# A change to a kernel

A Trainium2 kernel in Tile. Each change is traced through the code before it is run; then its result is given, and at the end why.

## The inputs

From the reference program:

~~~python
D_MODEL = 1024
BATCH = 1
SEQ = 512
DEPTH = 1
GRID_W = 64
CTX_LEN = 256
EPS = 1e-6
N_MOD = 6
HG_HEADS = 8
HG_DK = 128
HG_DV = 128
HG_WIDTH = HG_HEADS * HG_DK
HG_CHUNK = 32
CONV_WIDTH = D_MODEL
CONV_K = 3
N_HEADS = 16
N_KV_HEADS = 4
HEAD_DIM = 64
GQA_GROUP = N_HEADS // N_KV_HEADS
ATTN_WIDTH = N_HEADS * HEAD_DIM
KV_WIDTH = N_KV_HEADS * HEAD_DIM
Q_BLOCK = 128
ROPE_THETA = 10000.0
ATTN_SCALE = HEAD_DIM ** -0.5
N_BRANCHES = 3
IN_SPLITS = (HG_WIDTH,) * 5 + (CONV_WIDTH,) * 3 + (ATTN_WIDTH, KV_WIDTH, KV_WIDTH) + (D_MODEL,) * N_BRANCHES
IN_WIDTH = 5 * HG_WIDTH + 3 * CONV_WIDTH + ATTN_WIDTH + 2 * KV_WIDTH + N_BRANCHES * D_MODEL
N_EXPERTS = 16
EXPERT_FF = 1024
CAPACITY_FACTOR = 2
CHUNK = 64
MIX_WIDTH = D_MODEL
POOL_WIDTH = MIX_WIDTH // 2
POOL_WINDOWS = (2, 4, 8, 16)
POOL_GROUPS = len(POOL_WINDOWS)
POOL_GROUP_DIM = POOL_WIDTH // POOL_GROUPS
DN_WIDTH = MIX_WIDTH - POOL_WIDTH
DN_HEADS = 4
DN_HEAD_DIM = DN_WIDTH // DN_HEADS
CONV_K_2 = 4
def setup_inputs(seed=0):
    out = dict(first_inputs(seed))
    for name, value in second_inputs(seed + 1).items():
        if name != "x":
            out[name + "_2"] = value
    return out
def setup_inputs(seed=0):
    import zlib
    import numpy as np
    out = dict(_drawn_inputs(seed))
    spreads = {}
    factors = {'ctx': 6.029,
     'c_ctx': 2.868,
     'hg_norm_g': 4.095,
     'q_norm_g': 8.0,
     'k_norm_g': 8.0,
     'dt_bias_2': 64.0,
     'dn_out_norm_g_2': 4.206,
     'norm_xattn_g_2': 8.0,
     'mem_norm_g_2': 8.0,
     'a_log_2': 8.0,
     'norm_mlp_g_2': 6.505}
    for name, (base, spread) in spreads.items():
        noise = np.random.default_rng([zlib.crc32(name.encode()), seed]).standard_normal(out[name].shape)
        drawn = base * np.exp(spread * noise) if base else spread * noise
        out[name] = jnp.asarray(drawn.astype(out[name].dtype))
    for name, factor in factors.items():
        out[name] = (out[name] * factor).astype(out[name].dtype)
    return out
~~~

## The kernel

This version passes the check below. Parts that the changes do not touch are left out, as marked.

~~~python
import numpy as np
import concourse.bass as bass
import concourse.tile as tile
from concourse import mybir
FT = mybir.dt.float32
FR = mybir.dt.float32r
U8 = mybir.dt.uint8
AF = mybir.ActivationFunctionType
OP = mybir.AluOpType
AX = mybir.AxisListType
PSUM = bass.MemoryType.PSUM
D = 1024
KK = 8
S = 512
C = 256
T = S + C
EPS = 1e-6
PRIO = 200
FILLQ = (8,) * 8 + (0, 0)
NO = 1
LATE = 6
QD = 2
KEYS = 3
MODS = ((8, 11), (11, 14), (14, 17), (17, 24))
MU = 2
MG = 2
SOL = ((0, 8, 5, 1), (2, 9, 7, 3), (4, 6, 10, 11))
XB = 1
RB = 1
XQ = 1
VS = 0
HQ, HF, HB, HI, HG = 0, 1024, 2048, 3072, 4096
P5, P6, P7 = 5120, 6144, 7168
AQ, AK, AV = 8192, 9216, 9472
GATES = (9728, 10752, 11776)
# ... lines 36 to 62 left out
class Net:
    def __init__(self, tc, I, out, dbg=None):
        self.tc, self.nc, self.I, self.out, self.dbg = tc, tc.nc, I, out, dbg or {}
        self.ahead, self.loaded, self.neven, self.nodd = [], {}, 0, 0
    def dump(self, name, src):
        if name in self.dbg:
            self.nc.gpsimd.dma_start(self.dbg[name], src)
    def wload(self, src, c0, n=256, k0=0):
        w = self.wp.tile([128, KK, 256], FT, name="raw", tag="raw", bufs=3)
        self.nc.sync.dma_start(w[:, :, :n], src.rearrange("(kk p) n -> p kk n", p=128)[:, k0:k0 + KK, c0:c0 + n])
        if self.ahead:
            a = self.ahead.pop(0)
            self.loaded[a] = self.eload(*a)
        return w
    def wload2(self, src, c0, c1):
        w = self.wp.tile([128, KK, 256], FT, name="raw", tag="raw", bufs=3)
        v = src.rearrange("(kk p) n -> p kk n", p=128)
        self.nc.sync.dma_start(w[:, :, :128], v[:, :, c0:c0 + 128])
        self.nc.sync.dma_start(w[:, :, 128:], v[:, :, c1:c1 + 128])
        return w
    def wsplit(self, raw, n=256):
        nc = self.nc
        wh = self.wp.tile([128, KK, 256], FR, name="wh", tag="wh", bufs=2)
        wl = self.wp.tile([128, KK, 256], FR, name="wl", tag="wl", bufs=2)
        with self.tc.high_priority(offset=PRIO):
            for a in (0, 4):
                nc.scalar.copy(wh[:, a:a + 4, :n], raw[:, a:a + 4, :n])
                nc.vector.tensor_sub(wl[:, a:a + 4, :n], raw[:, a:a + 4, :n], wh[:, a:a + 4, :n].bitcast(FT))
        return wh, wl
    def lin_f(self, *args, **kw):
        for _ in self.lin_steps(*args, **kw):
            pass
    def lin_steps(self, ps, w, c0, x, t0, n, m=128):
        (wh, wl), (xh, xl) = w, x
        for k in range(KK):
            a, b = wh[:, k, c0:c0 + m], wl[:, k, c0:c0 + m]
            xa, xb = xh[k][:, t0:t0 + n], xl[k][:, t0:t0 + n]
            self.nc.tensor.matmul(ps, a, xa, start=k == 0, stop=False)
            self.nc.tensor.matmul(ps, a, xb, start=False, stop=False)
            self.nc.tensor.matmul(ps, b, xa, start=False, stop=k == KK - 1)
            yield
    def lin_f2(self, w, x, halves=False):
        ps = [self.lin() for a in range(2)]
        for t0 in (0, 256) if halves else (0,):
            n = 256 if halves else S
            for a in range(2):
                self.lin_f(ps[a][:, t0:t0 + n], w, 128 * a, x, t0, n)
        return ps
    def lin_n(self, ps, w, c0, x, t0, n, start=True, stop=True):
        (wh, wl), (xh, xl) = w, x
        for k in range(KK):
            a, b = wh[:, k, c0:c0 + n], wl[:, k, c0:c0 + n]
            xa, xb = xh[k][:, t0:t0 + 128], xl[k][:, t0:t0 + 128]
            self.nc.tensor.matmul(ps, xa, a, start=start and k == 0, stop=False)
            self.nc.tensor.matmul(ps, xa, b, start=False, stop=False)
            self.nc.tensor.matmul(ps, xb, a, start=False, stop=stop and k == KK - 1)
    def lin(self, name="lin"):
        return self.pp.tile([128, 512], FT, name=name, tag="lin", bufs=self.nlin)
    def rstd(self, ss, n, dst):
        nc = self.nc
        nc.scalar.activation(dst, ss, AF.Ln, bias=self.eps, scale=1.0 / n)
        nc.scalar.activation(dst, dst, AF.Exp, scale=-0.5)
    def log_sigmoid(self, dst, z, tmp):
        nc = self.nc
        nc.scalar.activation(tmp, z, AF.Abs)
        nc.scalar.activation(tmp, tmp, AF.Exp, scale=-1.0)
        nc.scalar.activation(tmp, tmp, AF.Ln, bias=self.one[:tmp.shape[0]])
        nc.vector.scalar_tensor_tensor(dst, z, 0.0, tmp, op0=OP.min, op1=OP.subtract)
    def constants(self):
        nc, tc, I = self.nc, self.tc, self.I
        with tc.high_priority():
            nc.scalar.preload_act_table_set("natural_log_exp_and_others")
        self.cp = tc.alloc_tile_pool(name="consts", bufs=1, side="left")
        cp = self.cp
        self.pa = cp.tile([128, 112], FT, name="pa")
        nc.gpsimd.dma_start(self.pa, I["cols_a"])
        self.kc = cp.tile([128, 466], FT, name="kc")
        nc.gpsimd.dma_start(self.kc, I["kc"])
        self.lvm = cp.tile([128, 7, 128], U8, name="lvm")
        self.ident = self.kc[:, :128]
        self.identr = cp.tile([128, 128], FR, name="identr")
        nc.vector.tensor_copy(self.identr, self.ident)
        self.ones = cp.tile([128, 128], FT, name="ones")
        nc.vector.memset(self.ones, 1.0)
        self.one = self.ones[:, 0:1]
        self.epst = cp.tile([128, 1], FT, name="epst")
        nc.vector.memset(self.epst, EPS)
        self.eps = self.epst[:, 0:1]
        self.mhalf = cp.tile([128, 1], FT, name="mhalf")
        nc.vector.memset(self.mhalf, -0.5)
        self.qkg = cp.tile([128, 2, 64], FT, name="qkg")
        nc.gpsimd.dma_start(self.qkg.rearrange("p a b -> p (a b)"),
                            bass.AP(tensor=I["qkg"].tensor, offset=I["qkg"].offset, ap=[[0, 128], [1, 128]]))
        self.pc = cp.tile([128, 101], FT, name="pc")
        self.lnd = cp.tile([128, 1], FT, name="lnd")
        nc.vector.memset(self.lnd, float(-0.5 * np.log(128.0)))
        self.rope = self.kc[:, 130:386].rearrange("p (a t i) -> p a t i", a=2, t=4)
        self.mod = cp.tile([128, 48, 2], FT, name="mod")
        self.ab = cp.tile([128, 8, 8], FT, name="ab")
        self.a2 = cp.tile([128, 8], FT, name="a2")
        self.lg0 = cp.tile([128, 16], FT, name="lg0")
        self.ssq = cp.tile([128, 4, 4], FT, name="ssq")
        self.wp = tc.alloc_tile_pool(name="weights", bufs=1, side="left")
    def mask_u8(self, dst, src):
        p = self.tc.alloc_tile_pool(name="maskp", bufs=1, side="left", reuse_waits="tile")
        t = p.tile(list(dst.shape), FT, name="maskf")
        self.nc.gpsimd.dma_start(t, src)
        self.nc.vector.tensor_copy(dst, t)
        p.release()
    def mod_start(self):
        nc, cp = self.nc, self.cp
        cc = self.pa[:, PC:PC + 16]
        t = cp.tile([128, 16], FT, name="ct")
        s = cp.tile([128, 16], FT, name="cs")
        self.log_sigmoid(s, cc, t)
        nc.scalar.activation(s, s, AF.Exp)
        self.cst = cp.tile([128, KK, 32], FT, name="cst")
        nc.vector.memset(self.cst, 0.0)
        nc.vector.tensor_mul(self.cst[:, :, 0], s[:, :8], cc[:, :8])
        nc.vector.tensor_mul(self.cst[:, :, 1], s[:, 8:], cc[:, 8:])
    def mod_cols(self, gs):
        nc = self.nc
        for g in gs:
# ... lines 186 to 190 left out
            part = self.ap.tile([128, 256], FT, name="mpart", tag="mpart", bufs=2)
            nc.scalar.copy(part, ps[:, :256])
            pt = self.pp.tile([128, 2, 128], FT, name="mcols", tag="tp", bufs=2)
# ... lines 194 to 197 left out
            nc.vector.tensor_add(self.mod[:, j], self.mod[:, j],
                                 self.pa[:, PAB + 2 * g:PAB + 2 * g + 2, None].to_broadcast([128, 2, 2]))
    def pow_rstd(self, dst, ss, n, sub=None):
        nc = self.nc
        nc.vector.tensor_scalar(dst, ss, 1.0 / n, EPS, op0=OP.mult, op1=OP.add)
        nc.gpsimd.tensor_tensor(dst, dst, self.mhalf[:, :1].to_broadcast(list(dst.shape)), op=OP.pow)
    def norm_in(self):
        nc, I = self.nc, self.I
        sp = self.ap
        xn = []
        src = [I["ctx"][0, 128 * t:128 * t + 128] for t in range(2)] + [I["x"][0, 128 * t:128 * t + 128] for t in range(4)]
        for t in range(6):
            x = sp.tile([128, D], FT, name=f"xn{t}")
            nc.sync.dma_start(x, src[t])
            xn.append(x)
        ss = sp.tile([128, 8], FT, name="ss")
        sq = sp.tile([128, D], FT, name="sqj")
        for t in range(6):
            nc.scalar.activation(sq, xn[t], AF.Square, accum_out=ss[:, t:t + 1])
            if t % 2:
                self.pow_rstd(ss[:, t - 1:t + 1], ss[:, t - 1:t + 1], D)
# ... lines 219 to 221 left out
    def norm_in2(self, xn, ks):
        nc, sp = self.nc, self.ap
        one = self.ab
        a, b = ks[0], ks[-1] + 1
        for q in range(2):
            nc.vector.scalar_tensor_tensor(one[:, 2 * q, a:b], self.mod[:, 8 + a:8 + b, q], 1.0, self.pa[:, PN1 + a:PN1 + b],
                                           op0=OP.add, op1=OP.mult)
            nc.vector.tensor_copy(one[:, 2 * q + 1, a:b], self.mod[:, a:b, q])
        for k in ks:
            pl = self.pp.tile([128, 512], FT, name="plat", tag="lvl", bufs=2)
# ... lines 232 to 235 left out
            for ps, n, q, (hh, hl) in ((pc[:, :C], C, 2, self.hc), (pl, S, 0, self.hx)):
                f = sp.tile([128, S], FT, name="hf", bufs=4)[:, :n]
                if q:
                    nc.scalar.activation(f, ps, AF.Identity, scale=one[:, q, k:k + 1], bias=one[:, q + 1, k:k + 1])
                else:
                    nc.vector.tensor_scalar(f, ps, one[:, q, k:k + 1], one[:, q + 1, k:k + 1], op0=OP.mult, op1=OP.add)
                nc.scalar.copy(hh[k], f)
                nc.vector.tensor_sub(hl[k], f, hh[k].bitcast(FT))
    def hgrn(self):
        nc, sp, W = self.nc, self.ap, self.I["w_in"][0]
        for hd in range(8):
            if hd % 2 == 0:
                v = sp.tile([128, 6, 256], FT, name="v", bufs=2)
# ... lines 249 to 256 left out
            if hd % 2:
                self.mod_cols(range(*MODS[hd // 2]))
        self.dump("aT", self.aT)
    def hgrn_head(self, hd, v):
        nc, sp, W = self.nc, self.ap, self.I["w_in"][0]
        q = sp.tile([128, S], FT, name="q", bufs=2)
        g = sp.tile([128, S], FT, name="g", bufs=2)
        Qf = sp.tile([128, 2 * T + 128], FT, name="Q", bufs=2)
        z = Qf[:, :2 * T]
        Q = z.rearrange("p (d t) -> p d t", d=2)
        Ff = sp.tile([128, 2 * T + 2], FT, name="F", bufs=1)
        F = Ff[:, :2 * T]
        Rf = sp.tile([128, 2 * S + 128], FT, name="R", bufs=2)
        R = Rf[:, :2 * S].rearrange("p (d t) -> p d t", d=2)
        wa = self.wsplit(self.wload2(W, HQ + 128 * hd, HF + 128 * hd))
        wb = self.wsplit(self.wload2(W, HB + 128 * hd, HG + 128 * hd))
        def zlin(d, w, c0):
            ps = self.lin()
            self.lin_f(ps[:, :C], w, c0, self.hc, 0, C)
            nc.scalar.copy(Q[:, d, :C], ps[:, :C])
            ps = self.lin()
            self.lin_f(ps, w, c0, self.hx, 0, S)
            nc.scalar.copy(Q[:, d, C:], ps)
        zlin(0, wa, 128)
        zlin(1, wb, 0)
        ps = self.lin()
        self.lin_f(ps, wa, 0, self.hx, 0, S)
        nc.scalar.copy(q, ps)
        ps = self.lin()
# ... lines 286 to 289 left out
        if hd == 0:
            km = sp.tile([128, 896], FT, name="km", tag="SA")
            nc.gpsimd.dma_start(km, self.I["km"])
            nc.vector.tensor_copy(self.lvm.rearrange("p a b -> p (a b)"), km)
        nc.scalar.activation(F, F, AF.Exp)
        nc.scalar.activation(z, z, AF.Exp)
        nc.vector.tensor_mul(R, F.rearrange("p (d t) -> p d t", d=2)[:, ::-1, C:], q[:, None, :].to_broadcast([128, 2, S]))
        AT = sp.tile([128, 4, 128], FT, name="AT", bufs=2)
        ks = sp.tile([128, S], FT, name="ks", tag="ln", bufs=1)
        nc.vector.tensor_add(ks, Q[:, 0, C:], Q[:, 1, C:])
        ps = self.pp.tile([128, 4, 128], FT, name="dps", tag="lvl", bufs=2)
        for c in range(4):
            nc.tensor.matmul(ps[:, c], ks[:, 128 * c:128 * c + 128], q[:, 128 * c:128 * c + 128], start=True, stop=True)
        nc.scalar.copy(AT, ps)
        tot, L = Ff, T
        def zigzag(x, n, m):
            v = x[:, :2 * (n + m)].rearrange("p (h y) -> p h y", h=2)[:, :, :n]
            return v.rearrange("p h (b x) -> p b h x", x=2 * m)[:, :, :, :m]
        for lv in range(7):
            m = 1 << lv
            nb = T // (2 * m)
            ps = self.pp.tile([128, 4, 128], FT, name="lps", tag="lvl", bufs=2)
            X, Y = zigzag(Qf, T, m), zigzag(Rf, S, m)
            n4 = 64 // m
            Xc = sp.tile([128, 4, 128], FT, name="Xc", bufs=2)
            nc.scalar.copy(Xc.rearrange("p c i -> p (c i)").rearrange("p (b h x) -> p b h x", h=2, x=m), X[:, C // (2 * m):])
            for c in range(4):
                nc.tensor.matmul(ps[:, c].rearrange("p (b h x) -> p b h x", h=2, x=m), Xc[:, c], Y[:, c * n4:(c + 1) * n4],
                                 start=True, stop=True)
            tx = tot[:, 1:1 + 2 * (L - 1)].rearrange("p (h y) -> p h y", h=2)[:, :, ::2].rearrange("p h b -> p b h")
            ty = tot[:, :2 * (L + 1)].rearrange("p (h y) -> p h y", h=2)[:, ::-1, C // m:L:2].rearrange("p h b -> p b h")
            nc.vector.tensor_mul(Y, Y, ty[:, :, :, None].to_broadcast([128, S // (2 * m), 2, m]))
            nc.vector.tensor_mul(X, X, tx[:, :, :, None].to_broadcast([128, nb, 2, m]))
            nc.vector.copy_predicated(AT, self.lvm[:, lv, None, :].to_broadcast([128, 4, 128]), ps)
            nt = sp.tile([128, 2 * nb + 2], FT, name=f"tot{lv}", bufs=1)
            tv = tot[:, :2 * L].rearrange("p (x two) -> p two x", two=2)
            nc.vector.tensor_mul(nt[:, :2 * nb], tv[:, 0], tv[:, 1])
            tot, L = nt, nb
        SA = sp.tile([128, 2, 5, 128], FT, name="SA", bufs=1)
        for d in range(2):
            order = [0, 1, 2, 3, 4] if d == 0 else [1, 0, 5, 4, 3]
            kT = sp.tile([128, 5, 128], FT, name="kT", bufs=2)
            for j0, j1 in ((0, 4), (4, 5)):
                ps = self.pp.tile([128, 4, 128], FT, name="ktp", tag="tp", bufs=2)
# ... lines 334 to 336 left out
            for j0, j1 in ((0, 4), (4, 5)):
                ps = self.pp.tile([128, 4, 128], FT, name="ups", tag="tp", bufs=2)
                for j in range(j0, j1):
                    nc.tensor.matmul(ps[:, j - j0], kT[:, j], v[:, order[j]], start=True, stop=True)
                for j in range(j0, j1):
                    if j == 0:
# ... lines 343 to 347 left out
        o = self.pp.tile([128, 4, 128], FT, name="ops", tag="o", bufs=1)
        for c in range(4):
            t = slice(128 * c, 128 * c + 128)
            nc.tensor.matmul(o[:, c], v[:, 2 + c], AT[:, c], start=True, stop=False)
            nc.tensor.matmul(o[:, c], SA[:, 0, 1 + c], R[:, 1, t], start=False, stop=False)
            nc.tensor.matmul(o[:, c], SA[:, 1, 4 - c], R[:, 0, t], start=False, stop=True)
        o2 = o.rearrange("p c i -> p (c i)")
        os = sp.tile([128, S], FT, name="os", bufs=1)
        sq = sp.tile([128, S], FT, name="sq", bufs=1)
        nc.scalar.copy(os, o2)
        nc.scalar.activation(sq, o2, AF.Square)
        ms = self.pp.tile([128, 512], FT, name="ms", tag="lvl", bufs=2)
        nc.tensor.matmul(ms, self.ones, sq, start=True, stop=True)
        ln = sp.tile([128, S], FT, name="ln", bufs=1)
        self.log_sigmoid(sq, g, ln)
        nc.scalar.activation(ln, ms, AF.Ln, bias=self.eps, scale=1.0 / 128)
        nc.vector.scalar_tensor_tensor(sq, ln, -0.5, sq, op0=OP.mult, op1=OP.add)
        nc.scalar.activation(sq, sq, AF.Exp)
        nc.vector.tensor_mul(sq, sq, g)
        nc.vector.scalar_tensor_tensor(self.aT[:, hd], os, self.pa[:, PHG + hd:PHG + hd + 1], sq, op0=OP.mult, op1=OP.mult)
    def split(self, h, l, src):
        self.nc.scalar.copy(h, src)
        self.nc.vector.tensor_sub(l, src, h.bitcast(FT))
    def branch_tiles(self):
        self.br = [[self.mp.tile([128, S], FR, name=f"br{p}{k}", tag=f"br{p}{k}") for k in range(KK)] for p in "hl"]
    def sigmoid(self, dst, z, tmp):
        self.log_sigmoid(dst, z, tmp)
        self.nc.scalar.activation(dst, dst, AF.Exp)
    def gates(self, gate):
        self.sig = []
        for g in range(4):
            if g % 2 == 0:
                sg = self.ew0.tile([128, 2, 1024], FT, name="sig", tag="ew0", bufs=2).rearrange("p a (b n) -> p (a b) n", b=2)
# ... lines 381 to 388 left out
    def merge(self, gate, wproj, first):
        nc = self.nc
        mp = self.tc.alloc_tile_pool(name="sgp", bufs=1, side="left", reuse_waits="tile")
        for g in range(4):
# ... lines 393 to 399 left out
            for a in range(2 - len(sg)):
                ps = self.lin()
                self.lin_f(ps, w, 128 * a, self.hx, 0, S)
                s = mp.tile([128, S], FT, name="sig", bufs=3)
                tmp = mp.tile([128, S], FT, name="sigt", bufs=2)
# ... lines 405 to 413 left out
            for a in range(2):
# ... lines 415 to 420 left out
                else:
                    nc.vector.tensor_mul(sg[a], ps, sg[a])
                    nc.gpsimd.tensor_add(y, y, sg[a])
        mp.release()
    def conv(self):
        nc, sp, W = self.nc, self.ap, self.I["w_in"][0]
        for g in range(4):
            w6 = self.wsplit(self.wload(W, P6 + 256 * g))
            p6 = []
            for a in range(2):
                ps = self.lin()
                self.lin_f(ps, w6, 128 * a, self.hx, 0, S)
                t = sp.tile([128, S], FT, name="p6", bufs=2)
# ... lines 434 to 437 left out
            for a in range(2):
# ... lines 439 to 442 left out
                u = sp.tile([128, S + 2], FT, name="u", bufs=2)
                nc.gpsimd.memset(u[:, 0:1], 0.0)
                nc.gpsimd.memset(u[:, S + 1:S + 2], 0.0)
                nc.vector.tensor_mul(u[:, 1:S + 1], ps, p6[a])
                y = sp.tile([128, S], FT, name="cy", bufs=2)
# ... lines 448 to 458 left out
    def rope_tables(self, w):
        nc = self.nc
        self.tab = self.qp.tile([128, 2, 4, 64], FT, name="tab")
        sc = 1.0 if w else 0.125
        ge = self.qkg[:, w].rearrange("p (i two) -> p two i", two=2)
        c, s = [self.tab[:, a].rearrange("p t (i two) -> p t two i", two=2) for a in range(2)]
        for e in range(2):
            g = ge[:, e, None, :].to_broadcast([128, 4, 32])
            nc.vector.scalar_tensor_tensor(c[:, :, e], self.rope[:, 0], sc, g, op0=OP.mult, op1=OP.mult)
            nc.vector.scalar_tensor_tensor(s[:, :, 1 - e], self.rope[:, 1], -sc if e else sc, g, op0=OP.mult, op1=OP.mult)
    def qk_stats(self, ps):
        nc, sp = self.nc, self.qp
        sq = sp.tile([128, 8, 64], FT, name="nsq", bufs=2)
        ss = sp.tile([128, 8], FT, name="nss", bufs=2)
        nc.scalar.activation(sq, ps.rearrange("p (h d) -> p h d", h=8), AF.Square)
        nc.vector.reduce_sum(ss, sq, axis=AX.X)
        self.pow_rstd(ss, ss, 64)
        return ss, sq
    def qk_norm(self, dst, ps, stats, which, t):
        nc = self.nc
        ss, sq = stats
        flat = dst.rearrange("p t (h d) -> p (t h) d", h=4)
        nc.vector.tensor_mul(flat, ps.rearrange("p (h d) -> p h d", h=8), ss[:, :, None].to_broadcast([128, 8, 64]))
        if t is None:
            nc.vector.tensor_mul(flat, flat, self.qkg[:, which, None, :].to_broadcast([128, 8, 64]))
            return
        tab = lambda a: self.tab[:, a, t:t + 2, None, :].to_broadcast([128, 2, 4, 64])
        four = lambda x: x.rearrange("p (t h) d -> p t h d", t=2)
        pair = lambda x: x.rearrange("p t h (i two) -> p t h i two", two=2)
        nc.vector.tensor_mul(pair(four(sq)), pair(four(flat))[:, :, :, :, ::-1], pair(tab(1)))
        nc.vector.tensor_mul(four(flat), four(flat), tab(0))
        nc.vector.tensor_add(flat, flat, sq)
    def attn_kv(self):
        nc, W = self.nc, self.I["w_in"][0]
        self.rope_tables(1)
        self.kn = self.kvp.tile([128, 6, 256], FT, name="kn")
        self.vn = self.kvp.tile([128, 6, 256], FT, name="vn")
# ... lines 496 to 505 left out
    def attn_keys(self, g):
        nc, sp = self.nc, self.ap
        kg = self.kn[:, :, None, 64 * g:64 * g + 64].to_broadcast([128, 6, 2, 64])
        kd = [sp.tile([128, 6, 2, 64], FR, name="kd", tag="P", bufs=4) for p in range(2)]
        nc.scalar.copy(kd[0], kg)
        nc.vector.tensor_sub(kd[1], kg, kd[0].bitcast(FT))
        kT = []
        for p in range(2):
            t_ = (self.ap2 if g % 2 else self.ap).tile([128, 768], FR, name=f"kT{p}")
            for a, b in ((0, 4), (4, 6)):
                ps = self.pp.tile([128, 4, 128], FR, name="ktp", tag="tp", bufs=self.ntp)
# ... lines 517 to 521 left out
    def attn_queries(self):
        nc, sp, W = self.nc, self.qp, self.I["w_in"][0]
        self.rope_tables(0)
        self.qT, st = [], {}
        for i in range(10):
            if i < 8:
                g, t2 = divmod(i, 2)
                if t2 == 0:
                    w = self.wsplit(self.wload(W, AQ + 256 * g))
                    self.qT.append([self.mp.tile([128, S], FR, name="qT", tag=f"br{p}{k}") for k in (2 * g, 2 * g + 1) for p in "hl"])
# ... lines 532 to 536 left out
            if 1 <= i < 9:
                ps, stats = st[i - 1]
                qn = sp.tile([128, 2, 256], FT, name="qn", bufs=2)
                self.qk_norm(qn, ps, stats, 0, 2 * ((i - 1) % 2))
                qd = st[i - 1] = sp.tile([128, 8, 2, 64], FR, name="qd", bufs=QD)
# ... lines 542 to 544 left out
            if i >= 2:
                g, t2 = divmod(i - 2, 2)
                for hp in range(2):
                    pt = self.pp.tile([128, 2, 2, 128], FR, name="qtp", tag="tp", bufs=2)
# ... lines 549 to 553 left out
    def attention(self):
        P, PT, sm = {}, {}, {}
        for i in range(36):
            if i < 32:
                if i % 4 == 0:
                    sm[i // 4] = self.ap.tile([128, 4, 2], FT, name="sm", bufs=2)
# ... lines 560 to 570 left out
            if p >= 0 and v == 2:
                self.attn_out(p)
            if i % 8 == KEYS and i < 24:
                self.kT.append(self.attn_keys(i // 8 + 1))
    def turned(self, n):
        pool, tag = (self.ap2, "PT") if n % 5 == 4 else (self.lp, f"hx{n % 5}")
        return pool.tile([128, 4, S], FT, name="PT", tag=tag)
    def advance(self, n):
        for _ in range(n):
            next(self.filler, None)
    def attn_scores(self, i, sm):
        nc, sp = self.nc, self.ap
        g, pair, t = i // 8, i // 4 % 2, i % 4
        kT, qT = self.kT[g], self.qT[g]
        P = []
        for hh in range(2):
            s = self.sps.tile([128, 768], FT, name="s", tag="s", bufs=2)
# ... lines 588 to 591 left out
            mx = sp.tile([128, 1], FT, name="mx", bufs=4)
            nc.vector.reduce_max(mx, s, axis=AX.X, negate=True)
            P.append(sp.tile([128, 768], FT, name="P", bufs=4))
            nc.scalar.activation(P[hh], s, AF.Exp, bias=mx, accum_out=sm[:, t, hh:hh + 1])
        return P
    def attn_turn(self, P, pt, t, a):
        nc = self.nc
        ps = self.pp.tile([128, 4, 128], FT, name="ptp", tag="tp", bufs=self.ntp)
        for i in range(4):
            kt = 2 * a + i // 2
            nc.tensor.transpose(ps[:, i], P[i % 2][:, 128 * kt:128 * kt + 128], self.ident)
        dst = pt[:, :, 128 * t:128 * t + 128]
        if a == 1:
            nc.vector.tensor_copy(dst, ps)
        else:
            nc.scalar.copy(dst, ps)
    def attn_values(self, p, PT, kts):
        g = p // 2
        if kts[0] == 0:
            self.oT = self.pp.tile([128, 512], FT, name="oT", tag="o", bufs=NO)
        for kt in kts:
            for hh in range(2):
                self.nc.tensor.matmul(self.oT[64 * hh:64 * hh + 64], self.vn[:, kt, 64 * g:64 * g + 64],
                                      PT[kt // 2][:, 2 * (kt % 2) + hh], start=kt == 0, stop=kt == 5)
    def attn_sums(self, k, sm):
        nc = self.nc
        nc.vector.reciprocal(sm, sm)
        self.br[0][k], self.br[1][k] = sh = [self.mp.tile([128, S], FR, name="ao", tag=f"br{p}{k}") for p in "hl"]
        s4 = [x.rearrange("p (t h d) -> p t h d", t=4, h=2) for x in sh]
        sb = sm[:, :, :, None].to_broadcast([128, 4, 2, 64])
        nc.gpsimd.tensor_copy(s4[0], sb)
        nc.gpsimd.tensor_sub(s4[1], sb, s4[0].bitcast(FT))
    def attn_out(self, k):
        nc = self.nc
        f = self.ap2.tile([128, S], FT, name="of", bufs=2)
        nc.scalar.copy(f, self.oT)
        sh = self.br[0][k], self.br[1][k]
        rb = self.pp.tile([128, 512], FT, name="rb", tag="tp", bufs=self.ntp)
        for t in range(4):
            for p in range(2):
                nc.tensor.matmul(rb[:, 128 * t:128 * t + 128], sh[p][:, 128 * t:128 * t + 128], self.identr,
                                 start=p == 0, stop=p == 1)
        nc.vector.tensor_mul(f, f, rb)
        self.split(sh[0], sh[1], f)
    def row(self, dst, cols, j0):
        nc = self.nc
        for a in range(2):
            ps = self.lin("rowp")
            for j in range(4):
                nc.tensor.matmul(ps[:, 128 * j:128 * j + 128], cols[:, j0 + 4 * a + j:j0 + 4 * a + j + 1].to_broadcast([128, 128]),
                                 self.ident, start=True, stop=True)
            nc.scalar.copy(dst[:, 512 * a:512 * a + 512], ps)
    def out_proj(self):
        nc, sp, I = self.nc, self.ap, self.I
# ... lines 646 to 649 left out
        x1 = self.x1 = self.xp.tile([128, 4, D], FT, name="x1", tag="x")
        ga = sp.tile([128, D], FT, name="ga")
        self.row(ga, self.mod[:, :, 0], 16)
        nc.gpsimd.dma_start(x1, I["x"][0].rearrange("(t p) d -> p t d", p=128))
        rw = sp.tile([128, KK, 16], FT, name="rw")
        nc.gpsimd.dma_start(rw, I["router_w"][0].rearrange("(kk p) e -> p kk e", p=128))
        nc.vector.scalar_tensor_tensor(self.a2, self.mod[:, 32:40, 0], 1.0, self.pa[:, PN2:PN2 + 8], op0=OP.add, op1=OP.mult)
        ps = self.pp.tile([128, 16], FT, name="lg0", tag="y", bufs=2)
# ... lines 658 to 660 left out
        lg = self.lg = self.pp.tile([128, 4, 16], FT, name="lg", tag="y", bufs=2)
        for g in range(4):
            w = self.wsplit(self.wload(I["w_out"][0], 256 * g))
            cs = slice(256 * g, 256 * g + 256)
            for t in range(4):
                ps = self.lin()
                self.lin_n(ps[:, :256], w, 0, (yh, yl), 128 * t, 256)
                y = sp.tile([128, 256], FT, name="yo", bufs=2)
# ... lines 669 to 671 left out
            for k in (2 * g, 2 * g + 1):
                ps = self.pp.tile([128, 4, 128], FT, name="x1t", tag="tp", bufs=2)
                for t in range(4):
                    nc.tensor.transpose(ps[:, t], x1[:, t, 128 * k:128 * k + 128], self.ident)
                hT = sp.tile([128, 4, 128], FT, name="x1T", bufs=2)
# ... lines 677 to 679 left out
    def route(self):
        nc, I, sp, rp = self.nc, self.I, self.mop, self.ap
        x1, lg = self.x1, self.lg
        r = rp.tile([128, 4], FT, name="r")
        nc.vector.reduce_sum(r, self.ssq, axis=AX.X)
        self.pow_rstd(r, r, D)
        aff = self.aff = sp.tile([128, 4, 16], FT, name="aff")
        mx = rp.tile([128, 4], FT, name="mx")
# ... lines 688 to 695 left out
        wk = [rp.tile([16, S], FT, name=f"wk{i}") for i in range(2)]
        ps = self.pp.tile([128, 512], FT, name="afp", tag="tp", bufs=2)
# ... lines 698 to 700 left out
        m8 = rp.tile([16, 8], FT, name="m8")
# ... lines 702 to 709 left out
        ps = self.pp.tile([128, 4, 16], FT, name="slp", tag="y", bufs=2)
        for t in range(4):
            nc.tensor.transpose(ps[:, t], msk[:, 128 * t:128 * t + 128], self.ident[:16, :16])
        self.slot = sp.tile([128, 4, 16], FT, name="slot")
        nc.vector.tensor_copy(self.slot, ps)
        self.h2 = sp.tile([128, 4, D], FT, name="h2")
        for t in range(4):
            nc.scalar.activation(self.h2[:, t], x1[:, t], AF.Copy, scale=r[:, t:t + 1])
        self.gfrow = sp.tile([128, D], FT, name="gfrow")
        self.row(self.gfrow, self.mod[:, :, 0], 40)
    def eload(self, src, e, k0):
        if (src, e, k0) in self.loaded:
            return self.loaded.pop((src, e, k0))
        if e % 2:
            t, b = (("raw", 3), ("wh", 2), ("wl", 2))[(0, 0, 0, 1, 1, 2, 2)[self.nodd % 7]]
            w = self.wp.tile([128, KK, 256], FT, name="ew", tag=t, bufs=b).rearrange("p (a b) n -> p a (b n)", b=4)
            self.nodd += 1
        else:
            p, b = (("ewp", 4), ("ew0", 2), ("ewq", 2))[(0, 0, 0, 0, 1, 1, 2, 2)[self.neven % 8]]
            w = getattr(self, p).tile([128, 2, 1024], FT, name="ew", tag=p, bufs=b)
# ... lines 730 to 732 left out
    def pair_mm(self, src, p, lhs):
        ps = [self.lin("pair") for j in range(2)]
        for k0 in range(0, KK, 2):
            w = [self.eload(src, 2 * p + e, k0) for e in range(2)]
            for k in range(2):
                for j in range(2):
                    for e in range(2):
                        self.nc.tensor.matmul(ps[j][64 * e:64 * e + 64], lhs[:, k0 + k, 64 * e:64 * e + 64],
                                              w[e][:, k, 512 * j:512 * j + 512], start=k0 + k == 0, stop=k0 + k == 7)
        return ps
    def expert_pair(self, p):
        nc, I, sp = self.nc, self.I, self.ep
        G = self.xtp.tile([128, 4, 2, 64], FT, name="G", bufs=2)
# ... lines 746 to 748 left out
        XT = self.xtp.tile([128, KK, 128], FT, name="XT", bufs=XB)
        for a in range(2):
            ps = self.pp.tile([128, 4, 128], FT, name="xtp", tag="tp", bufs=2)
# ... lines 752 to 759 left out
        hT = sp.tile([128, KK, 128], FT, name="hT", bufs=1)
        g2 = self.pair_mm("w_gate", p, XT)
        sg2 = []
        for j in range(2):
            sg = sp.tile([128, 512], FT, name="sg", bufs=3)
# ... lines 765 to 767 left out
        ps = self.pp.tile([128, 512], FT, name="gtp", tag="tp", bufs=2)
        for t in range(4):
            nc.tensor.transpose(ps[:, 128 * t:128 * t + 128], Gf[:, t], self.ident)
        GT = self.sp.tile([128, S], FT, name="GT", bufs=2)
        nc.scalar.copy(GT, ps)
        ps = self.pp.tile([128, 2], FT, name="wsp", tag="tp", bufs=2)
        for t in range(4):
            nc.tensor.matmul(ps, Gf[:, t], self.aff[:, t, 2 * p:2 * p + 2], start=t == 0, stop=t == 3)
        ws = sp.tile([128, 1], FT, name="ws", bufs=2)
# ... lines 777 to 779 left out
        for j in range(2):
            nc.vector.tensor_mul(sg2[j], sg2[j], u2[j])
            ps = self.pp.tile([128, 4, 128], FT, name="htp", tag="tp", bufs=2)
# ... lines 783 to 787 left out
        for j in range(2):
            ys = self.sp.tile([128, 512], FT, name="ys", bufs=2)
# ... lines 790 to 792 left out
    def scatter(self, t, GT, ys2):
        for j in range(2):
            o = self.pp.tile([128, 512], FT, name="sps", tag="y", bufs=2)
            self.nc.tensor.matmul(o, GT[:, 128 * t:128 * t + 128], ys2[j], start=True, stop=True)
            m = self.x1[:, t, 512 * j:512 * j + 512]
            self.nc.vector.tensor_add(m, m, o)
    def norm_pair(self, x, pr, r, gain, dst, tmp, tag="b", bufs=3):
        nc = self.nc
        xn = tmp.tile([128, 2, D], FT, name="nx", bufs=2)
        for i in range(2):
            nc.vector.tensor_scalar(xn[:, i], x[i], r[:, i:i + 1], None, op0=OP.mult)
        for b in range(4):
            ps = self.pp.tile([128, 2, 256], FT, name="ntp", tag=tag, bufs=bufs)
# ... lines 806 to 814 left out
    def chunk_norm(self, t, g, tmp, gain, dst):
        nc = self.nc
        q = tmp.tile([128, 256], FT, name="nq", bufs=2)
        nc.scalar.activation(q, self.x1[:, t, 256 * g:256 * g + 256], AF.Square, accum_out=self.ssq[:, t, g:g + 1])
        if g == 3 and t % 2:
            p = t // 2
            r = tmp.tile([128, 2], FT, name="nr", bufs=2)
            nc.vector.reduce_sum(r, self.ssq[:, t - 1:t + 1], axis=AX.X)
            self.pow_rstd(r, r, D)
            self.norm_pair([self.x1[:, t - 1], self.x1[:, t]], p, r, gain, dst, tmp)
    def hl(self, pool, name, n):
        return [[pool.tile([128, n], FR, name=f"{name}{p}{k}") for k in range(KK)] for p in "hl"]
    def mem_norm(self):
        nc, lp = self.nc, self.lp
        r = self.cp.tile([128, 2], FT, name="memr")
        m = lp.tile([128, 2, D], FT, name="mem", tag="hx2")
        self.mst = lp.tile([128, 4, 512], FT, name="mst", tag="hx3")
        ss = self.cp.tile([128, 2], FT, name="memss")
# ... lines 833 to 838 left out
        h, l = [lp.tile([128, KK, 256], FR, name=f"mT{p}", tag=f"hx{p}") for p in range(2)]
        for b in range(4):
            ps = self.pp.tile([128, 2, 256], FT, name="mtp", tag="tp", bufs=2)
# ... lines 842 to 852 left out
        nc, I, mT = self.nc, self.I, self.mT
# ... lines 854 to 868 left out
    def entry2(self, last):
        nc, sp, x = self.nc, self.ap, self.x1
        fin = []
        for pr in range(2):
            xf = sp.tile([128, 2, D], FT, name="xf", bufs=2)
            ss = sp.tile([128, 2, 2], FT, name="ss", bufs=2)
            for i in range(2):
# ... lines 876 to 878 left out
                sq = sp.tile([128, D], FT, name="sqj")
# ... lines 880 to 890 left out
    def bcast_row(self, dst, i):
        r = self.I["rows"]
        self.nc.gpsimd.dma_start(dst, bass.AP(tensor=r.tensor, offset=r.offset + i * D, ap=[[0, 128], [1, D]]))
    def delta_load(self):
        nc, I, sp = self.nc, self.I, self.bgp
        self.f2 = sp.tile([128, 3, 128], FT, name="f2")
        nc.gpsimd.dma_start(self.f2.rearrange("p a b -> p (a b)"), I["kc2"])
        self.m2 = sp.tile([128, 7, 128], U8, name="m2")
        self.mask_u8(self.m2.rearrange("p a b -> p (a b)"), I["km2"])
        self.baw = sp.tile([128, KK, 8], FT, name="baw")
        nc.gpsimd.dma_start(self.baw, I["w_in_2"][0].rearrange("(kk p) n -> p kk n", p=128)[:, :, 2560:2568])
        self.al = sp.tile([36, 2], FT, name="al")
        nc.gpsimd.dma_start(self.al[32:36], I["ad"])
    def delta_prep(self):
        nc, I, sp = self.nc, self.I, self.bgp
        tp, raw, al = self.dt, self.baw, self.al
        wf = self.wp.tile([128, KK, 256], FT, name="raw", tag="raw", bufs=3)
# ... lines 908 to 910 left out
        ps = self.lin()
        self.lin_f(ps[:36], self.wsplit(wf, 36), 0, self.hn, 0, S, m=36)
        bg = sp.tile([64, S], FT, name="bg")
        t1, t2, t3 = [tp.tile([36, S], FT, name="bt", tag=t) for t in ("pw0", "pw1", "eg")]
        nc.vector.memset(bg, 0.0)
        self.sigmoid(bg[0:4], ps[0:4], t1[0:4])
        A = slice(32, 36)
# ... lines 918 to 927 left out
        mk = tp.tile([36, S], U8, name="bmk")
# ... lines 929 to 937 left out
        self.bgs = sp.tile([128, S], FR, name="bgs")
        self.split(self.bgs[:64], self.bgs[64:], bg)
        self.sel = sp.tile([128, 8], FR, name="sel")
        for a in range(2):
            nc.vector.tensor_add(self.sel[:, 4 * a:4 * a + 4], self.ident[:, 32 * a:32 * a + 4], self.ident[:, 64 + 32 * a:68 + 32 * a])
        ps = self.pp.tile([128, 4, 36], FT, name="bgc", tag="tp", bufs=2)
        for c in range(4):
            nc.tensor.transpose(ps[:, c], bg[:36, 128 * c:128 * c + 128], self.ident[:36, :36])
        self.bgc = sp.tile([128, 4, 36], FT, name="bgc")
        nc.vector.tensor_copy(self.bgc, ps)
    def silu_conv(self, dst, ps, blk):
        nc, sp = self.nc, self.dt
        w = [self.pc[:, QCV + 12 * i + blk:QCV + 12 * i + blk + 1] for i in range(4)]
        y = sp.tile([128, S], FT, name="cvy", bufs=2)
        nc.scalar.activation(y, ps, AF.Copy, scale=w[3])
        for i in (2, 1, 0):
            sh = 3 - i
            nc.vector.scalar_tensor_tensor(y[:, sh:], ps[:, :S - sh], w[i], y[:, sh:], op0=OP.mult, op1=OP.add)
        t = sp.tile([128, S], FT, name="cvt", bufs=2)
        self.sigmoid(dst, y, t)
        nc.vector.tensor_mul(dst, dst, y)
    def delta_in(self, hd):
        nc, sp, W = self.nc, self.dt, self.I["w_in_2"][0]
        X = self.hn
        t4 = lambda name, pool=sp, **kw: pool.tile([128, 4, 128], FT, name=name, **kw)
        qT, kT, vT = [sp.tile([128, S], FT, name=n, bufs=2) for n in ("dq", "dk", "dv")]
        w = self.wsplit(self.wload2(W, 512 + 128 * hd, 1024 + 128 * hd))
        for a, (dst, blk) in enumerate(((qT, hd), (kT, 4 + hd))):
# ... lines 966 to 968 left out
            sq = sp.tile([128, S], FT, name="cvt", bufs=2)
            nc.scalar.activation(sq, dst, AF.Square)
            ss = self.pp.tile([128, 512], FT, name="dss", tag="b", bufs=3)
# ... lines 972 to 976 left out
        ps = self.lin()
        self.lin_f(ps, w, 0, X, 0, S)
        self.silu_conv(vT, ps, 8 + hd)
        ps = self.lin()
        self.lin_f(ps, w, 128, X, 0, S)
        z = self.dp.tile([128, S], FT, name=f"dz{hd}")
        zs = sp.tile([128, S], FT, name="cvy", bufs=2)
# ... lines 984 to 986 left out
        gr = self.pp.tile([128, 4, 128], FT, name="gr", tag="b", bufs=3)
# ... lines 988 to 994 left out
        col = self.dp.tile([128, 4, 3], FT, name=f"col{hd}")
# ... lines 996 to 1001 left out
        br = self.pp.tile([128, 4, 128], FT, name="brow", tag="b", bufs=3)
        nc.tensor.matmul(br.rearrange("p c i -> p (c i)"), self.sel[:, hd:hd + 1].to_broadcast([128, 128]), self.bgs, start=True, stop=True)
        LT = t4(f"LT{hd}", self.dp)
        ps = self.pp.tile([128, 4, 128], FT, name="kk", tag="b", bufs=3)
# ... lines 1006 to 1009 left out
        at = t4(f"at{hd}", self.dp)
        ps = self.pp.tile([128, 4, 128], FT, name="qk", tag="b", bufs=3)
# ... lines 1012 to 1018 left out
        ps = self.pp.tile([128, 4, 128], FT, name="ktk", tag="tp", bufs=2)
# ... lines 1020 to 1023 left out
        ps = self.pp.tile([128, 4, 128], FT, name="vtk", tag="tp", bufs=2)
# ... lines 1025 to 1028 left out
    def delta_solve(self):
        nc, sp = self.nc, self.dt
        ps4 = lambda name, tag, bufs: self.pp.tile([128, 4, 128], FT, name=name, tag=tag, bufs=bufs)
        heads = range(4)
        tags = [(t, 2) for t in ("dq", "dk", "dv", "cvy", "cvt")] + [("dm", 1), ("eg", 1)]
        mats = [sp.tile([128, 4, 128], FT, name="sol", tag=t, bufs=b) for t, b in tags for _ in range(b)]
        Dm, Tm, Ym = [[mats[j] for j in js] for js in SOL]
        vst = [sp.tile([128, 4, 128], FT, name="vst", tag=f"pw{i}") for i in range(2)]
# ... lines 1037 to 1040 left out
        for lv in range(1, 7):
            for h in heads:
                LT = self.dh[h][2]
# ... lines 1044 to 1064 left out
        self.pp = self.tc.alloc_tile_pool(name="psum_h", bufs=1, side="right", reuse_waits="tile", space=PSUM)
        St = [None] * 4
        o = [ps4(f"ops{h}", f"o{h}", 1) for h in heads]
        for c in range(4):
            for h in heads:
                z, col, LT, at, qe, kt, vb = self.dh[h]
                ps = self.pp.tile([128, 128], FT, name="vnp", tag="y2", bufs=2)
# ... lines 1072 to 1077 left out
                if c < 3:
                    vs = vst[c % 2][:, h]
                    nc.scalar.activation(vs, ps, AF.Copy, scale=col[:, c, 0:1])
                    pu = self.pp.tile([128, 128], FT, name="stp", tag="z2", bufs=2)
# ... lines 1082 to 1090 left out
        for h in heads:
# ... lines 1092 to 1094 left out
            ms = self.pp.tile([128, 512], FT, name="dms", tag=("y2", "z2")[h % 2], bufs=2)
# ... lines 1096 to 1100 left out
    def pool_group(self, gi, halves=False):
        nc, sp, I = self.nc, self.dt, self.I
        if gi == 0:
            self.wpool = sp.tile([128, 4, 128], FT, name="wpool")
            nc.gpsimd.dma_start(self.wpool, I["w_pool_2"][0].rearrange("g c d -> c g d"))
            self.ypool = self.yp.tile([128, 4, S], FT, name="ypool")
        w = self.wsplit(self.wload(I["w_in_2"][0], 128 * gi, 128), 128)
        ps = self.lin()
# ... lines 1109 to 1111 left out
        u = sp.tile([128, S], FT, name="pu", tag="cvy", bufs=2)
        nc.scalar.copy(u, ps)
        cur = u
        for i in range(gi + 1):
            sh = 1 << i
            nx = sp.tile([128, S], FT, name="pw", tag=f"pw{i % 2}")
# ... lines 1118 to 1121 left out
        pl = sp.tile([128, S], FT, name="pl", tag="cvt", bufs=2)
        nc.vector.scalar_tensor_tensor(pl, cur, 1.0 / wd, u, op0=OP.mult, op1=OP.subtract)
        t = sp.tile([128, 16], FT, name="pe", bufs=2)
        nc.vector.tensor_mul(t[:, :wd - 1], cur[:, :wd - 1], self.kc[:, 450:450 + wd - 1])
        nc.vector.tensor_sub(pl[:, :wd - 1], t[:, :wd - 1], u[:, :wd - 1])
        ps = self.pp.tile([128, 512], FT, name="pmx", tag="b", bufs=3)
        nc.tensor.matmul(ps, self.wpool[:, gi], pl, start=True, stop=True)
        nc.scalar.activation(self.ypool[:, gi], ps, AF.Copy, scale=self.pc[:, QPS + gi:QPS + gi + 1])
    def add_lin(self, src, x, gain, dst, tmp):
        for g in range(4):
            w = self.wsplit(self.wload(src[0], 256 * g))
            for t in range(4):
                ps = self.lin()
                self.lin_n(ps[:, :256], w, 0, x, 128 * t, 256)
                d = self.x1[:, t, 256 * g:256 * g + 256]
                self.nc.vector.tensor_add(d, d, ps[:, :256])
                self.chunk_norm(t, g, tmp, gain, dst)
    def mem_head(self, g):
        nc, sp = self.nc, self.ap
        raw = sp.tile([128, 4, 256], FT, name="mraw", bufs=RB)
        nc.gpsimd.dma_start(raw[:, :2].rearrange("p j n -> p (j n)"), self.mkd[:, 512 * g:512 * g + 512])
        nc.gpsimd.dma_start(raw[:, 2:], self.mvd.rearrange("p (j n) -> p j n", j=2)[:, :, 256 * g:256 * g + 256])
        h, l = [sp.tile([128, 4, 256], FR, name=f"mkv{p}", bufs=2) for p in "hl"]
        self.split(h, l, raw)
        return h, l
    def cross(self):
        nc, sp, I = self.nc, self.ap, self.I
        passes = ((0, 0), (0, 1), (1, 0))
        kv = self.mem_head(0)
        for g in range(4):
            w = self.wsplit(self.wload(I["w_xq_2"][0], 256 * g))
            q = [sp.tile([128, 2, S], FR, name=f"xq{p}", bufs=XQ) for p in "hl"]
# ... lines 1154 to 1158 left out
            P = sp.tile([128, 4, 256], FT, name="xP", bufs=2)
            for t in range(4):
                s = self.pp.tile([128, 256], FT, name="xs", tag="b", bufs=3)
# ... lines 1162 to 1165 left out
                st = sp.tile([128, 4], FT, name="xst", bufs=3)
# ... lines 1167 to 1171 left out
            PT = [sp.tile([128, 2, S], FR, name=f"xPT{p}", bufs=XQ) for p in "hl"]
            for j in range(2):
                ps = self.pp.tile([128, 4, 128], FT, name="xpt", tag="tp", bufs=2)
# ... lines 1175 to 1177 left out
            for a in range(2):
                k = 2 * g + a
                o = self.pp.tile([128, 512], FT, name="xo", tag="b", bufs=3)
# ... lines 1181 to 1185 left out
    def mlp(self):
        nc, sp, I = self.nc, self.ap, self.I
        self.fgrow = sp.tile([128, D], FT, name="fgrow")
        self.bcast_row(self.fgrow, 1)
        for half in range(2):
            ah, al = [], []
            for g in range(8):
                w = self.wsplit(self.wload(I["w_up_2"][0], 2048 * half + 256 * g))
                for ps in self.lin_f2(w, self.hn, half == 0 and g == 0):
                    r = sp.tile([128, S], FT, name="mr", bufs=2)
                    nc.scalar.activation(r, ps, AF.Relu)
                    nc.vector.tensor_mul(r, r, r)
                    h_ = sp.tile([128, S], FR, name="mh", bufs=18)
                    l_ = sp.tile([128, S], FR, name="ml", bufs=18)
# ... lines 1200 to 1202 left out
            for g in range(4):
                w = [self.wsplit(self.wload(I["w_down_2"][0], 256 * g, k0=16 * half + 8 * j)) for j in range(2)]
                for t in range(4):
# ... lines 1206 to 1211 left out
                    if half:
                        q = sp.tile([128, 256], FT, name="nq", bufs=2)
# ... lines 1214 to 1216 left out
    def final(self, t):
        nc, sp, x = self.nc, self.ap, self.x1
        r = sp.tile([128, 1], FT, name="fr", bufs=2)
        nc.vector.reduce_sum(r, self.ssq[:, t:t + 1], axis=AX.X)
        self.pow_rstd(r, r, D)
        nc.vector.scalar_tensor_tensor(x[:, t], x[:, t], r, self.fgrow, op0=OP.mult, op1=OP.mult)
        nc.sync.dma_start(self.out[0, 128 * t:128 * t + 128], x[:, t])
    def build(self):
        tc = self.tc
        P = lambda name, side="right", **kw: tc.alloc_tile_pool(name=name, bufs=1, side=side, reuse_waits="tile", **kw)
# ... lines 1227 to 1229 left out
        self.aT = self.xp.tile([128, KK, S], FT, name="aT", tag="x")
        self.hcp = P("hctx", "left")
        self.hc = [[self.hcp.tile([128, C], FR, name=f"hc{p}{k}") for k in range(KK)] for p in "hl"]
        self.lp = P("long")
        hx = [self.lp.tile([128, 4, S], FR, name="hx", tag=f"hx{i}") for i in range(4)]
# ... lines 1235 to 1252 left out
        self.yT = self.xp.tile([128, KK, S], FT, name="yT", tag="x")
# ... lines 1254 to 1270 left out
        self.fill = lambda: self.sps.tile([128, 768], FT, name="fill", tag="s", bufs=2)[:, :512]
# ... lines 1272 to 1285 left out
        self.lin = lambda name="lin": self.pp.tile([128, 512], FT, name=name, tag="gu", bufs=4)
# ... lines 1287 to 1290 left out
        self.mkd, self.mvd = [self.nc.dram_tensor(n, (128, 2 * D), FT, kind="Internal").ap() for n in ("mk_dram", "mv_dram")]
# ... lines 1292 to 1308 left out
        self.sp = P("scatter")
        self.fgrow = self.sp.tile([128, D], FT, name="fgrow0")
# ... lines 1311 to 1339 left out
        for hd in range(4):
# ... lines 1341 to 1356 left out
        hl2 = lambda: [[self.hnp.tile([128, S], FR, name=f"hx{p}{k}", tag=f"hx{p}{k}") for k in range(KK)] for p in "hl"]
# ... lines 1358 to 1378 left out
_INS = ["x", "ctx", "ada_w", "w_in", "w_proj_a", "w_proj_b", "w_proj_c", "w_out", "router_w", "w_gate", "w_up", "w_down",
        "mem_2", "w_in_2", "w_pool_2", "w_out_2", "w_xq_2", "w_xk_2", "w_xv_2", "w_xo_2", "w_up_2", "w_down_2",
        "cols_a", "cols_c", "rows", "qkg", "ad", "kc", "km", "kc2", "km2"]
_OUTS = [((1, 512, 1024), "float32")]
def host_arrays(inputs):
    d = {k: np.ascontiguousarray(inputs[k]) for k in _INS if k in inputs}
    def cols(names):
        return np.ascontiguousarray(np.concatenate([np.asarray(inputs[k]).reshape(-1, 128).T for k in names], axis=1))
    d["cols_a"] = cols(("c", "c_ctx", "ada_b", "norm1_g", "norm2_g", "hg_norm_g", "conv_w"))
    d["cols_c"] = cols(("norm_mix_g_2", "pool_scale_2", "conv_w_2", "norm_xattn_g_2", "mem_norm_g_2", "norm_mlp_g_2",
                        "final_norm_g", "final_norm_g_2", "dn_out_norm_g_2"))
    d["rows"] = np.concatenate([np.asarray(inputs[k]).reshape(1, -1) for k in ("final_norm_g", "final_norm_g_2")], axis=0)
    d["qkg"] = np.concatenate([np.asarray(inputs["q_norm_g"]), np.asarray(inputs["k_norm_g"])], axis=1)
    d["ad"] = np.ascontiguousarray(np.concatenate([np.asarray(inputs["a_log_2"]), np.asarray(inputs["dt_bias_2"])], axis=0).T)
    d["kc"], d["km"], d["kc2"], d["km2"] = shape_constants()
    return d
def kernel(**inputs):
    import concourse.bacc as bacc
    from concourse.bass_utils import run_bass_kernel_spmd
    nc = bacc.Bacc("TRN2", target_bir_lowering=False, num_devices=1)
    arrays = host_arrays(inputs)
    I = {k: nc.dram_tensor(f"in_{k}", v.shape, mybir.dt.from_np(v.dtype), kind="ExternalInput").ap() for k, v in arrays.items()}
    out = nc.dram_tensor("out", (1, S, D), FT, kind="ExternalOutput").ap()
    with tile.TileContext(nc) as tc:
        Net(tc, I, out).build()
    r = run_bass_kernel_spmd(nc, [{f"in_{k}": v for k, v in arrays.items()}], core_ids=[0])
    return r.results[0]["out"]
~~~

## The check

Each version is built for the chip and then run in the instruction-level simulator with its race detector on. The run must end, and the outputs must be finite and agree with the reference within bounds. A version can fail by a data race, a semaphore race, a deadlock, NaN or inf, wrong values, a read of memory that it has not written, or a refusal by the build. The simulator fills memory that was never written with NaN and refuses most reads of bytes that still belong to an earlier tile. Tile gives a tile its slot at its first write; tiles of one tag take their slots in the order in which the code first writes them, while other ready work may be reordered; a deadlock over slots is found when the kernel is built.

## Change 1, to the kernel above

~~~diff
--- before.py
+++ after.py
@@ -20,7 +20,7 @@
 NO = 1
 LATE = 6
 QD = 2
-KEYS = 3
+KEYS = 5
 MODS = ((8, 11), (11, 14), (14, 17), (17, 24))
 MU = 2
 MG = 2
@@ -29,6 +29,7 @@
 RB = 1
 XQ = 1
 VS = 0
+HE = lambda nc: nc.gpsimd
 HQ, HF, HB, HI, HG = 0, 1024, 2048, 3072, 4096
 P5, P6, P7 = 5120, 6144, 7168
 AQ, AK, AV = 8192, 9216, 9472
@@ -142,9 +143,11 @@
         self.ident = self.kc[:, :128]
         self.identr = cp.tile([128, 128], FR, name="identr")
         nc.vector.tensor_copy(self.identr, self.ident)
-        self.ones = cp.tile([128, 128], FT, name="ones")
-        nc.vector.memset(self.ones, 1.0)
-        self.one = self.ones[:, 0:1]
+        one, oner = [cp.tile([128, 1], ty, name="one") for ty in (FT, FR)]
+        nc.vector.memset(one, 1.0)
+        nc.vector.tensor_copy(oner, one)
+        self.one = one[:, 0:1]
+        self.ones, self.onesr = [x.to_broadcast([128, 128]) for x in (one, oner)]
         self.epst = cp.tile([128, 1], FT, name="epst")
         nc.vector.memset(self.epst, EPS)
         self.eps = self.epst[:, 0:1]
@@ -353,12 +356,10 @@
             nc.tensor.matmul(o[:, c], SA[:, 1, 4 - c], R[:, 0, t], start=False, stop=True)
         o2 = o.rearrange("p c i -> p (c i)")
         os = sp.tile([128, S], FT, name="os", bufs=1)
-        sq = sp.tile([128, S], FT, name="sq", bufs=1)
         nc.scalar.copy(os, o2)
-        nc.scalar.activation(sq, o2, AF.Square)
         ms = self.pp.tile([128, 512], FT, name="ms", tag="lvl", bufs=2)
-        nc.tensor.matmul(ms, self.ones, sq, start=True, stop=True)
-        ln = sp.tile([128, S], FT, name="ln", bufs=1)
+        self.square_sums(ms, o2, self.aT[:, hd], *[sp.tile([128, S], FR, name=n, bufs=1) for n in ("ln", "sq")], HE(nc))
+        sq, ln = [sp.tile([128, S], FT, name=n, bufs=1) for n in ("sq", "ln")]
         self.log_sigmoid(sq, g, ln)
         nc.scalar.activation(ln, ms, AF.Ln, bias=self.eps, scale=1.0 / 128)
         nc.vector.scalar_tensor_tensor(sq, ln, -0.5, sq, op0=OP.mult, op1=OP.add)
@@ -368,6 +369,13 @@
     def split(self, h, l, src):
         self.nc.scalar.copy(h, src)
         self.nc.vector.tensor_sub(l, src, h.bitcast(FT))
+    def square_sums(self, ps, x, sq, h, l, eng):
+        nc = self.nc
+        nc.scalar.activation(sq, x, AF.Square)
+        nc.scalar.activation(h, x, AF.Square)
+        eng.tensor_sub(l, sq, h.bitcast(FT))
+        for i, p in enumerate((h, l)):
+            nc.tensor.matmul(ps, self.onesr, p, start=i == 0, stop=i == 1)
     def branch_tiles(self):
         self.br = [[self.mp.tile([128, S], FR, name=f"br{p}{k}", tag=f"br{p}{k}") for k in range(KK)] for p in "hl"]
     def sigmoid(self, dst, z, tmp):
~~~

### Trace

1. The diff, hunk by hunk.
- `KEYS = 5`: `attn_keys` is traced at i = 5, 13, 21 instead of 3, 11, 19; touches tags "P" (bufs=4), `kT0`/`kT1` in `ap`/`ap2`, PSUM tag "tp".
- `HE = lambda nc: nc.gpsimd`: engine for the new subtraction.
- `constants`: `ones` [128,128] FT is replaced by two [128,1] tiles, FT and FR, both `name="one"`, in pool `consts`; `self.ones` and `self.onesr` become broadcast views.
- `hgrn_head`: the square and the single matmul into `ms` (PSUM tag "lvl") become `square_sums`; two FR tiles named "ln", "sq" and then two FT tiles named "sq", "ln", each bufs=1; `self.aT[:, hd]` is scratch.
- `square_sums`: two Squares on ScalarE, one subtraction, two matmuls.

2. The pool and the tags in `constants`. The pool is `tc.alloc_tile_pool(name="consts", bufs=1, side="left")`. The new line is `one, oner = [cp.tile([128, 1], ty, name="one") for ty in (FT, FR)]`. No `tag` and no `bufs` is passed. Do two tiles of one name share a tag? The passing code relies on that elsewhere: `self.lin`-free cases such as `sp.tile([128, S], FT, name="q", bufs=2)` rotate over eight heads with a name only, and `silu_conv` makes `name="cvy", bufs=2` while `pool_group` and `delta_solve` join it through `tag="cvy"`. Some tiles meant to live together get distinct names, as in `name=f"hc{p}{k}"` and `name=f"wk{i}"`. The name is therefore the tag: `one` and `oner` share tag "one" with one slot.

3. Slots by hand. `nc.vector.memset(one, 1.0)` is the first write of `one` and takes the only slot. `nc.vector.tensor_copy(oner, one)` is the first write of `oner` and needs a slot of tag "one". The slot frees only when `one` is released, and the release depends on every accessor of `one`. One accessor is this very `tensor_copy`, which reads `one`. The copy waits on the slot, the slot waits on the release, the release waits on the copy: a cycle of one instruction.

4. Does anything break the cycle? The later readers only lengthen it. `log_sigmoid` reads `bias=self.one[:tmp.shape[0]]` in `mod_start`, in every head and in `sigmoid` up to the delta part, while `oner` is read by `nc.tensor.matmul(ps, self.onesr, p, ...)` from head 0 on. In head 0, `self.log_sigmoid(sq, g, ln)` reads `one` and the matmuls read `oner`; head 1 reads both again. Both tiles must be live at once and a single slot cannot hold them. No printed line gives tag "one" a second buffer: the only lines left out of `constants`' neighbourhood do not include this allocation. The cycle is independent of the schedule and is a deadlock over slots, found at build.

5. Could a refusal come earlier, while tracing? New operands, one at a time.
- `tensor_copy(oner, one)`: VectorE, SBUF FT to SBUF FR, [128,1]; an SBUF to SBUF copy with 4-byte elements.
- `self.onesr` as stationary operand: FR, partitions from dim 0, free step 0 with count 128; the moving operand `p` is FR [128,512], output 512 fp32, one bank. Dtypes agree on both sides. The builder accepts this shape at `self.sel[:, hd:hd + 1].to_broadcast([128, 128])` against FR `self.bgs`.
- `self.ones` FT broadcast: its other users lie in left-out lines of `delta_in` and `delta_solve`; they cannot be checked.
- `eng.tensor_sub(l, sq, h.bitcast(FT))` on GpSimd: the Trainium skill, "PSUM — Partial Sum Buffer", states that GpSimd can neither read nor write PSUM. Here `l`, `h` and `sq = self.aT[:, hd]` are all SBUF; `x = o2` in PSUM is read only by ScalarE. Legal.
- `nc.scalar.activation(h, x, AF.Square)` writes FR into SBUF, not PSUM, 4 bytes an element.
Nothing printed points to an operand refusal.

6. Slot order of "ln" and "sq" in `hgrn_head`. Argument order gives h = FR "ln", l = FR "sq". Tag "ln" also holds `ks` (`tag="ln", bufs=1`). Order of first writes for "ln": `ks`, h, FT `ln`, next head's `ks`. `ks` is last read by the four `dps` matmuls, well before h is written. h is read by the subtraction and matmul 0; FT `ln` is first written by the `Abs` in `log_sigmoid`, which those readers do not depend on. For "sq": l, then FT `sq`, written by `scalar_tensor_tensor` in `log_sigmoid` after matmul 1 reads l. `Ln` of `ms` needs both matmuls and neither needs the FT tiles. Heads 0, 3 and 7 run the same chain, with no cycle. Sizes stay 2048 bytes a partition.

7. `self.aT[:, hd]` as scratch. The first Square writes it, GpSimd reads it, the closing `scalar_tensor_tensor(self.aT[:, hd], os, ...)` overwrites it. All three are tracked accesses of one tile, so the write-after-read gets its wait. The first write of `aT` moves earlier within head 0; it is the first tile of tag "x", so the slot is free.

8. PSUM. Bank "o" is read three times by ScalarE alone (copy, two Squares), and the next head's matmuls wait on the release of `o`. `ms` takes `start=True` at i = 0 and accumulates at i = 1 over the same 512 columns; the `Ln` reads it after both. The sum h + l reproduces the square. The removed lines carried the waits of the old `sq`, replaced by those of step 6.

9. `KEYS`. `i % 8 == 5 and i < 24` holds at 5, 13, 21 and appends kT[1], kT[2], kT[3]; `attn_scores` first needs them at i = 8, 16, 24. The `kd` tiles share the four "P" slots with `P`; their readers, and the lines that consume `P`, are left out, so a slot cycle there can be neither shown nor excluded. If present it would be a deadlock too.

10. Weighing. Steps 2 to 4 give a fault that is certain on every schedule: two live tiles on the single slot of tag "one", with the copy reading one and writing the other. It arises at build, before any simulation, so races, NaN and wrong values cannot be met first. Step 5 found no operand refusal ahead of it; steps 6 to 8 close. The forecast is a deadlock over slots reported by the build.

Verdict before the run: it deadlocks (chance of passing: 4 in 100).

### Result

The version deadlocked.

~~~text
DeadlockException: Deadlock detected!
Tile one_67 (needed by I-69, InstTensorCopy from kernel.py::148) is waiting for a slot of tag 'one' (without tag= or offset=, a tile's tag is its name) of pool 'consts' (bufs=1); all of that tag's slots are held by one_66.
Tile ln_970 (needed by I-971, InstActivation from kernel.py::128) is waiting for a slot of tag 'ln' (without tag= or offset=, a tile's tag is its name) of pool 'hgp' (bufs=1); all of that tag's slots are held by ln_962.
Tile mpart_1386 (needed by I-1387, InstTensorCopy from kernel.py::195) is waiting for a slot of tag 'mpart' (without tag= or offset=, a tile's tag is its name) of pool 'hgp' (bufs=2); all of that tag's slots are held by mpart_1350, mpart_1368.
Tile F_1555 (needed by I-1731, InstActivation from kernel.py::128) is waiting for a slot of tag 'F' (without tag= or offset=, a tile's tag is its name) of pool 'hgp' (bufs=1); all of that tag's slots are held by F_983.
Tile g_1553 (needed by I-1730, InstTensorCopy from kernel.py::290) is waiting for a slot of tag 'g' (without tag= or offset=, a tile's tag is its name) of pool 'hgp' (bufs=2); all of that tag's slots are held by g_619, g_981.
Tile lin_1960 (needed by I-1961, InstMatmult from kernel.py::101) is waiting for a slot of tag 'lin' (without tag= or offset=, a tile's tag is its name) of pool 'psum_a' (bufs=3); all of that tag's slots are held by lin_1377, lin_1705, lin_1934.
Tile Q_1913 (needed by I-1959, InstTensorCopy from kernel.py::279) is waiting for a slot of tag 'Q' (without tag= or offset=, a tile's tag is its name) of pool 'hgp' (bufs=2); all of that tag's slots are held by Q_1554, Q_982.
Tile raw_2325 (needed by I-2326, InstDMACopy from kernel.py::73) is waiting for a slot of tag 'raw' (without tag= or offset=, a tile's tag is its name) of pool 'weights' (bufs=3); all of that tag's slots are held by raw_2270, raw_2288, raw_2306.
[cut]
~~~

## Trying a fix

Steps 2 to 4 found this fault. The message's first line has one_67, needed by I-69, the tensor_copy at line 148, waiting for the single slot of tag 'one' held by one_66. The later lines of the cut message, ln, mpart, F and others, queue behind it. A repair must give both tiles their own slot.

~~~diff
--- before.py
+++ after.py
@@ -144,5 +144,5 @@
         self.identr = cp.tile([128, 128], FR, name="identr")
         nc.vector.tensor_copy(self.identr, self.ident)
-        one, oner = [cp.tile([128, 1], ty, name="one") for ty in (FT, FR)]
+        one, oner = [cp.tile([128, 1], ty, name=n) for n, ty in (("one", FT), ("oner", FR))]
         nc.vector.memset(one, 1.0)
         nc.vector.tensor_copy(oner, one)
~~~

With names "one" and "oner" each tile has its own tag and slot, so the copy at line 148 waits only for the memset. Two [128, 1] tiles still take less space than the old [128, 128] one. The remaining risks are the "P" slots with KEYS at 5, whose readers are partly left out, and broadcast float32 ones in left-out matmuls. The "ln" and "sq" orders close by step 6, so a pass is more likely than not. Chance of passing: 77 in 100.

The patched version passed the check.

The pass confirms that separate tags for `one` and `oner` remove the deadlock, and that the waits on 'ln', 'mpart' and 'F' were no cycles of their own. It was not run on a chip. The patch cures the fault, adds no ordering, and gives up no part of the change. The forecast's float32 broadcast matmuls were a guess at left-out lines. No run tested `KEYS = 5` alone. No other printed place shows the slip.

## Why change 1 failed

The rule that decides is that without `tag=` or `offset=` a tile's tag is its name, as the message states. With the pool's `bufs=1` and no `bufs` passed in the call, one constant name in a comprehension gives all its tiles one slot, and an instruction that reads one of them while first writing another waits on itself.

Before the change there was a single `ones` tile, with `self.one` as a slice of it, so no second tile asked for the slot.

On a chip. The build stops while the instructions are being ordered, so no program exists and nothing reaches a chip.

The trace in hindsight. Steps 2 to 4 decided it, and they hold. One detail of step 9 is false: it calls the readers of `kd` and the lines that consume `P` left out, yet the `tensor_sub` in `attn_keys` that reads `kd[0]` and the transposes in `attn_turn` that read `P` are printed. The other readers of `kd` and the calls to `attn_turn` are left out. Step 5 placed the other users of `self.ones` in left-out lines of `delta_in` and `delta_solve`, a guess. The patched version settles the open doubts for the check: the broadcast operands build, the 'ln' and 'sq' chains of step 6 hold no cycle of their own, and `KEYS = 5` gives no slot cycle on tag "P".

To carry over. Where a change allocates several tiles of one pool under one `name` without `tag` or `offset`, in a comprehension or elsewhere, count the tiles of that name that are live together against `bufs`. An instruction that reads one of them and first writes another needs two slots.
